# A change to a kernel

A Trainium2 kernel in Tile. Each change is traced through the code before it is run; then its result is given, and at the end why.

## The inputs

From the reference program:

~~~python
D_MODEL = 1024
BATCH = 1
SEQ = 2048
DEPTH = 1
CHUNK = 64
EXPAND = 2
E_A = EXPAND * D_MODEL // 2
E_B = EXPAND * D_MODEL // 2
A_GROUPS = 8
A_BLOCK = 128
B_GROUPS = 8
CONV_WIDTH = 31
PLE_DIM = 256
NORM_EPS = 1e-6
LN_EPS = 1e-5
N_IN = 3 * E_A + 3 * E_B + 2 * D_MODEL
SPLIT_IDX = [E_A, 2 * E_A, 3 * E_A, 3 * E_A + E_B, 3 * E_A + 2 * E_B,
             3 * E_A + 3 * E_B, 3 * E_A + 3 * E_B + D_MODEL]
kernel_name = "hybrid_gmlp_conformer_gated_trunk"
_drawn_inputs = setup_inputs
def setup_inputs(seed: int = 0) -> dict:
    key = jax.random.key(seed)
    ks = jax.random.split(key, 20)
    f32 = jnp.float32
    nrm = lambda k, shape, scale: jax.random.normal(k, shape, f32) * scale
    return {
        "x": nrm(ks[0], (BATCH, SEQ, D_MODEL), 1.0),
        "p": nrm(ks[1], (DEPTH, BATCH, SEQ, PLE_DIM), 1.0),
        "norm_g": 1.0 + nrm(ks[2], (DEPTH, D_MODEL), 0.05),
        "w_in": nrm(ks[3], (DEPTH, D_MODEL, N_IN), D_MODEL ** -0.5),
        "b_in": nrm(ks[4], (DEPTH, N_IN), 0.02),
        "a_ln_g": 1.0 + nrm(ks[5], (DEPTH, E_A), 0.05),
        "a_ln_b": nrm(ks[6], (DEPTH, E_A), 0.02),
        "a_ws": nrm(ks[7], (DEPTH, A_GROUPS, A_BLOCK, A_BLOCK), A_BLOCK ** -0.5),
        "a_bs": 1.0 + nrm(ks[8], (DEPTH, A_GROUPS, A_BLOCK), 0.1),
        "b_conv_w": nrm(ks[9], (DEPTH, CONV_WIDTH, E_B), CONV_WIDTH ** -0.5),
        "b_conv_b": nrm(ks[10], (DEPTH, E_B), 0.02),
        "b_gn_g": 1.0 + nrm(ks[11], (DEPTH, E_B), 0.05),
        "b_gn_b": nrm(ks[12], (DEPTH, E_B), 0.02),
        "w_pa": nrm(ks[13], (DEPTH, E_A, D_MODEL), E_A ** -0.5),
        "w_pb": nrm(ks[14], (DEPTH, E_B, D_MODEL), E_B ** -0.5),
        "w_out": nrm(ks[15], (DEPTH, D_MODEL, D_MODEL), D_MODEL ** -0.5),
        "ple_norm_g": 1.0 + nrm(ks[16], (DEPTH, D_MODEL), 0.05),
        "w_ple_gate": nrm(ks[17], (DEPTH, D_MODEL, D_MODEL), D_MODEL ** -0.5),
        "w_ple": nrm(ks[18], (DEPTH, PLE_DIM, D_MODEL), PLE_DIM ** -0.5),
        "final_g": 1.0 + nrm(ks[19], (D_MODEL,), 0.05),
    }
def setup_inputs(seed=0):
    import zlib
    import numpy as np
    out = dict(_drawn_inputs(seed))
    spreads = {}
    factors = {'b_in': 5.833,
     'a_ln_g': 6.916,
     'a_ln_b': 31.952,
     'a_bs': 3.316,
     'b_conv_b': 8.0,
     'b_gn_g': 5.645,
     'b_gn_b': 26.707,
     'ple_norm_g': 25.757}
    for name, (base, spread) in spreads.items():
        noise = np.random.default_rng([zlib.crc32(name.encode()), seed]).standard_normal(out[name].shape)
        drawn = base * np.exp(spread * noise) if base else spread * noise
        out[name] = __import__('jax').numpy.asarray(drawn.astype(out[name].dtype))
    for name, factor in factors.items():
        out[name] = (out[name] * factor).astype(out[name].dtype)
    return out
~~~

## The kernel

This version passes the check below.

~~~python
from contextlib import ExitStack
import concourse.bass as bass
import concourse.tile as tile
from concourse import mybir
from concourse._compat import with_exitstack
F32 = mybir.dt.float32
F32R = mybir.dt.float32r
AF = mybir.ActivationFunctionType
ALU = mybir.AluOpType
PSUM = bass.MemoryType.PSUM
P = 128
S = 2048
D = 1024
KT = D // P
TAPS = 31
HALO = TAPS - 1
PLE_K = 2
T = 512
NB = S // T
NT = T // P
RMS_EPS = 1e-6
LN_EPS = 1e-5
LATENCY, SAME = 130.0, {"dve": 60.0, "act": 60.0}
TABLE, DMA_NS, DMA_RATE = 1283.0, 2000.0, 360.0
WINDOW, GRACE, SWITCH = 1500, 50.0, 100
W = 2 * T
NS = S // W
WARM = 12
AHEAD, PACE = 12.0, (0.35, 0.35, 0.2, 0.65, 0.5)
LAG = (600, 600, 600, 600, 1000)
EARLY = 24
BUFS = {"B": 28, "c": 2, "d": 4, "w": 7, "r": 4, "s": 4, "a": 7, "n": 4}
ORDER = "G0 A0 z0 A1 G1 a0 b0 A2 z1 G2 a1 b1 A3 z2 G3 a2 b2 z3 a3 b3".split()
ORDER = [(o[0], int(o[1])) for o in ORDER]
PARTS = ("T1", "B11", "B22", "B21", "T2", "T3", "T4")
ALL = slice(0, T)
class Plan:
    def __init__(self, tc):
        self.tc = tc
        self.ops = []
        self.seen = {}
        self.rings = {}
        self.far = set()
        self.lag = 0
        self.rank = []
    def add(self, engine, ns, ins, out, *ins_, also=(), table=None):
        me, wait, tiles = len(self.ops), set(), set()
        aps = [(a, False) for a in ins_ if hasattr(a, "offset")] + [(a, True) for a in (out, *also)]
        for a, writes in aps:
            if a.space not in (bass.MemoryType.SB, PSUM) and a.name not in self.far:
                continue
            row = a.ap[0][0]
            first = a.offset % row
            last = first + sum(step * (n - 1) for step, n in a.ap[1:])
            past = self.seen.get(a.name)
            if past is None:
                past = self.seen[a.name] = []
                t = a.tensor
                self.rings.setdefault(t.tag, (t.tag_meta.bufs, []))[1].append(a.name)
            tiles.add(a.name)
            whole = a.space == PSUM
            over = [op for f, l, op, w in past if (w or writes) and (whole or (f <= last and first <= l))]
            wait.update(over)
            if writes:
                past[:] = [p for p in past if not (first <= p[0] and p[1] <= last)]
            past.append((first, last, me, writes))
        wait.discard(me)
        self.ops.append((engine, ns, ins, wait, tiles, table))
        self.rank.append(me + self.lag)
    def fix_order(self):
        ops, seq = self.ops, self.schedule()
        last = {}
        for i in seq:
            engine, many = ops[i][0], ops[i][2]
            for ins in many if isinstance(many, list) else [many]:
                if engine in last:
                    info = mybir.DependencyInfo(mybir.DependencyClass.NoSync, mybir.DependencyReason.DATA)
                    self.tc.add_manual_dep(ins.ins, last[engine], info, reason="plan")
                last[engine] = ins.ins.name
    def schedule(self):
        ops, rank = self.ops, self.rank
        n = len(ops)
        by_rank = sorted(range(n), key=lambda i: rank[i])
        users = [[] for _ in range(n)]
        left = [len(op[3]) for op in ops]
        for i, op in enumerate(ops):
            for p in op[3]:
                users[p].append(i)
        ring_of = {t: tag for tag, (_, ts) in self.rings.items() for t in ts}
        place = {t: k for _, ts in self.rings.values() for k, t in enumerate(ts)}
        uses = {}
        for op in ops:
            for t in op[4]:
                uses[t] = uses.get(t, 0) + 1
        opened = {tag: 0 for tag in self.rings}
        freed = {tag: [] for tag in self.rings}
        begun, last_use = set(), {}
        done = [0.0] * n
        cand = {e: set() for e in ("pe", "dve", "act", "dma")}
        ready = [0.0] * n
        for i in range(n):
            if not left[i]:
                cand[ops[i][0]].add(i)
        free = dict.fromkeys(cand, 0.0)
        table, order, oldest, gone = None, [], 0, [False] * n
        def slot(i):
            at = 0.0
            for t in ops[i][4]:
                if t in begun:
                    continue
                tag = ring_of[t]
                bufs = self.rings[tag][0]
                k = place[t]
                if opened[tag] != k:
                    return None
                if k >= bufs:
                    if len(freed[tag]) <= k - bufs:
                        return None
                    at = max(at, sorted(freed[tag])[k - bufs])
            return at
        while len(order) < n:
            while gone[by_rank[oldest]]:
                oldest += 1
            best = None
            for e, c in cand.items():
                picks = []
                for i in c:
                    if rank[i] > rank[by_rank[oldest]] + WINDOW:
                        continue
                    at = slot(i)
                    if at is not None:
                        picks.append((max(free[e], ready[i], at), i))
                if not picks:
                    continue
                t0 = min(picks)[0]
                near = [(t, i) for t, i in picks if t <= t0 + GRACE]
                start, i = min(near, key=lambda p: rank[p[1]] + (0 if ops[p[1]][5] in (None, table) else SWITCH))
                if best is None or start < best[0]:
                    best = (start, e, i)
            start, e, i = best
            ns = ops[i][1]
            if ops[i][5] not in (None, table) or isinstance(ops[i][2], list) and len(ops[i][2]) > 1:
                table = ops[i][5]
                ns += TABLE
            free[e] = start + ns
            done[i] = start + ns + (DMA_NS if e == "dma" else 0.0)
            cand[e].remove(i)
            gone[i] = True
            order.append(i)
            for t in ops[i][4]:
                if t not in begun:
                    begun.add(t)
                    opened[ring_of[t]] += 1
                uses[t] -= 1
                last_use[t] = max(last_use.get(t, 0.0), done[i] + LATENCY)
                if not uses[t]:
                    freed[ring_of[t]].append(last_use[t])
            for u in users[i]:
                same = ops[u][0] == e
                ready[u] = max(ready[u], done[i] + (SAME.get(e, 0.0) if same else LATENCY))
                left[u] -= 1
                if not left[u]:
                    cand[ops[u][0]].add(u)
        return order
class Sup:
    def __init__(self, s):
        self.s = s
        self.tok = slice(s * W, (s + 1) * W)
        self.at, self.raw, self.bv = {}, None, {}
        self.gu, self.sz, self.sg, self.hc = {}, {}, {}, {}
class Block:
    def __init__(self, i):
        self.i, self.s, self.h = i, i // 2, slice(i % 2 * T, i % 2 * T + T)
        self.tok = slice(i * T, (i + 1) * T)
        self.r = None
@with_exitstack
def hybrid_trunk_kernel(
    ctx, tc, x, xT, pT, w_s, w_v, w_pa, w_pa2, w_pb, w_pb2, w_out, w_pg, w_ple, wsT, bs, vecs, b_in, b_v, conv_w, consts, outT
):
    nc = tc.nc
    pe = nc.tensor
    cst = ctx.enter_context(tc.tile_pool(name="cst", bufs=1))
    sb = ctx.enter_context(tc.tile_pool(name="sb", bufs=1))
    psp = ctx.enter_context(tc.tile_pool(name="psp", bufs=1, space=PSUM))
    far = ctx.enter_context(tc.tile_pool(name="far", bufs=1, space=bass.MemoryType.DRAM))
    plan = Plan(tc)
    def tt(out, a, b, op):
        plan.add("dve", out.free_size() / 0.96 + 152, nc.vector.tensor_tensor(out, a, b, op), out, a, b)
    def stt(out, a, s, b, op0, op1):
        ins = nc.vector.scalar_tensor_tensor(out, a, s, b, op0, op1)
        plan.add("dve", out.free_size() / 0.96 + (152 if isinstance(s, float) else 211), ins, out, a, s, b)
    def ts(out, a, s0, s1, op0, op1=ALU.bypass):
        ins = nc.vector.tensor_scalar(out, a, s0, s1, op0, op1)
        plan.add("dve", out.free_size() / (0.96 if a.space == PSUM or out.free_size() < 256 else 1.92) + 170, ins, out, a, s0, s1)
    def ac(out, a, func, **kw):
        both = func == AF.Ln
        load = [nc.scalar.preload_act_table_set("natural_log_exp_and_others")] if both else []
        ins = nc.scalar.copy(out, a) if func == AF.Copy and not kw else nc.scalar.activation(out, a, func, **kw)
        table = None if func in (AF.Copy, AF.Identity, AF.Square) else AF.Ln if func == AF.Exp else func
        ns = out.free_size() / 1.2 + (163 if a.space == PSUM else 195) + 97 * sum(not isinstance(v, float) for v in kw.values())
        extra = [kw["accum_out"]] if "accum_out" in kw else []
        plan.add("act", ns, load + [ins], out, a, kw.get("bias"), kw.get("scale"), also=extra, table=table)
    def mm(out, lhsT, rhs, start, stop, **kw):
        n = rhs.free_size() / 2.4
        ns = 4 * n + 9 if rhs.dtype == F32 else n + 13.5
        plan.add("pe", ns, pe.matmul(out, lhsT=lhsT, rhs=rhs, start=start, stop=stop, **kw), out, lhsT, rhs)
    def words(a):
        return a.bitcast(F32) if a.dtype == F32R else a
    def dma(out, a):
        ns = 4 * P * out.free_size() / DMA_RATE
        plan.add("dma", ns, nc.sync.dma_start(words(out), words(a)), out, a)
    def memset(out, value):
        plan.add("dve", out.free_size() / 1.92 + 129, nc.vector.memset(out, value), out)
    def ring(tag, shape, dt=F32):
        return sb.tile([P, *shape], dt, name=tag, tag=tag, bufs=BUFS[tag])
    def work(dt=F32):
        return ring("a", [T], dt)
    class Tiles(list):
        pass
    def slots(n, dt=F32R):
        four = [[ring("B", [2, T], dt) for _ in range(n)] for _ in range(KT // 2)]
        out = []
        for i in range(n):
            out.append(Tiles(four[k // 2][i][:, k % 2, :] for k in range(KT)))
            out[i].tiles = [f[i] for f in four]
        return out
    def psum(tag="ps", bufs=6):
        return psp.tile([P, T], F32, name=tag, tag=tag, bufs=bufs)
    def dram(name, shape):
        t = far.tile([P, *shape], F32, name=name, tag=name)
        plan.far.add(t.name if hasattr(t, "name") else t[:].name)
        return t
    zero = work(F32R)
    memset(words(zero), 0.0)
    for _ in range(WARM):
        ps = psum()
        mm(ps, zero[:, :P], zero, True, True)
    eps = cst.tile([P, 2], F32, name="eps")
    memset(eps[:, 0:1], RMS_EPS)
    memset(eps[:, 1:2], LN_EPS)
    vec = cst.tile([P, 8, KT], F32, name="vec")
    g_x, g_aln, b_aln, b_cv, g_gn, b_gn, g_pl, g_fi = (vec[:, i, :] for i in range(8))
    half = cst.tile([P, 3, KT], F32, name="half")
    con = cst.tile([P, 2, P], F32, name="con")
    ident, o1024 = con[:, 0, :], con[:, 1, :]
    conr = cst.tile([P, 2, P], F32R, name="conr")
    centre, o128 = conr[:, 0, :], conr[:, 1, :]
    bi = cst.tile([P, 64], F32, name="bi")
    ws = cst.tile([P, KT, P], F32, name="ws")
    bt = cst.tile([P, KT, P], F32, name="bt")
    cw = cst.tile([P, KT, TAPS], F32, name="cw")
    shapes = {"xs": [3, 2 * NT], "bst": [2 * NT, 2, 6], "mv": [2 * NT, 2], "vs": [3, 2 * NT]}
    small = {k: cst.tile([P, *v], F32, name=k) for k, v in shapes.items()}
    def load_vectors():
        dma(vec, vecs)
    def load_constants():
        for i, g in enumerate((g_pl, g_fi)):
            ts(half[:, i, :], g, -0.5, None, ALU.mult)
        ts(half[:, 2, :], b_aln, float(D), None, ALU.mult)
        dma(con, consts[:, 0:2, :])
    def load_more_constants():
        con2 = work()[:, : 2 * P].rearrange("p (c i) -> p c i", i=P)
        dma(con2, consts[:, 2:4, :])
        ac(conr, con2, AF.Copy)
        dma(bi, b_in)
        dma(cw, conv_w)
        none = work()[:, : KT * HALO].rearrange("p (g i) -> p g i", i=HALO)
        memset(none, 0.0)
        dma(glu[:, :, :HALO], none)
    def setup_mixer():
        dma(ws, wsT)
        dma(bt, bs.partition_broadcast(P))
        memset(ws[64:128, :, 0:64], 0.0)
        for c in range(2):
            ps = psum()
            mm(ps, o1024, ws[:, 4 * c : 4 * c + 4, :], True, True)
            pv = ps.rearrange("p (g i) -> p g i", i=P)
            for j in range(4):
                g = 4 * c + j
                stt(bt[:, g, :], pv[:, j, :], half[:, 2, g : g + 1], bt[:, g, :], ALU.mult, ALU.add)
    kept_w = {}
    ple = dram("ple", [KT, S])
    part_a = dram("part_a", [KT, S])
    glu = dram("glu", [KT, HALO + S])
    far_of = [{k: dram(f"{k}{s}", [KT, W]) for k in ("V", "ya", "yb", "ga", "gb", "zb")} for s in range(NS)]
    for k in ("ya", "yb"):
        far_of[1][k + "sum"] = dram(k + "sum", [KT // 2, 4, T])
    far_of[1]["m"] = dram("m", [KT, W])
    def split(hi, lo, src):
        ac(hi, src, AF.Copy)
        tt(lo, src, words(hi), ALU.subtract)
    def load_w(w, n, keep=False, stay=False, use=True):
        shape = list(w.shape[1:])[1:]
        if stay:
            hi, lo = (ring("B", [2, T], F32R).rearrange("p c (k i) -> p (c k) i", i=P) for _ in range(2))
        else:
            hi, lo = ring("w", shape, F32R), ring("w", shape, F32R)
        kept = kept_w.get((w.name, n))
        if kept and use:
            for t, d in zip((hi, lo), kept):
                dma(t, d)
            return hi, lo
        raw = ring("r", shape)
        dma(raw, w[n])
        split(hi, lo, raw)
        if keep:
            kept = kept_w[w.name, n] = [dram(f"{w.name}_{n}{p}", shape) for p in "hl"]
            for t, d in zip((hi, lo), kept):
                dma(d, t)
        return hi, lo
    def load_units(s, w, pairs, keep=True):
        got = [[] for _ in pairs]
        if (w.name, pairs[0], 0) in kept_w:
            for i in range(7):
                for n, g in zip(pairs, got):
                    g.append(ring("w", [2, KT // 2, P], F32R))
                    dma(g[i], kept_w[w.name, n, i])
            return got
        src = []
        for n in pairs:
            raw = [ring("r", [2, T]) for _ in range(2)]
            for i in range(2):
                dma(raw[i], w[n, i].rearrange("p (c i) -> p c i", i=T))
            a21, a11, a22, a12 = raw[0][:, 0, :], raw[0][:, 1, :], raw[1][:, 0, :], raw[1][:, 1, :]
            src.append({"a21": a21, "a11": a11, "a22": a22, "a12": a12})
        def total(out, a, b):
            for q in src:
                q[out] = ring("s", [T])
                tt(q[out], q[a], q[b], ALU.add)
        total("s1", "a21", "a22")
        total("s2", "a11", "s1")
        for i, name in enumerate(("s1", "a11", "s4", "a12", "s2", "s3", "a22")):
            if name == "s4":
                total("s4", "a12", "s2")
            if name == "s3":
                total("s3", "a11", "a21")
            for n, q, g in zip(pairs, src, got):
                t = ring("w", [2, KT // 2, P], F32R)
                flat = t.rearrange("p c k i -> p c (k i)")
                split(flat[:, 0, :], flat[:, 1, :], q[name])
                g.append(t)
                if keep:
                    d = kept_w[w.name, n, i] = dram(f"{w.name}{n}_{i}", [2, KT // 2, P])
                    dma(d, t)
        return got
    def product(w, xh, xl, h=ALL):
        hi, lo = w
        ps = psum()[:, h]
        most = list(range(KT - 2))
        order = [(a, k) for k in most for a in "hm"] + [("l", k) for k in most] + [(a, k) for k in (KT - 2, KT - 1) for a in "hml"]
        for j, (a, k) in enumerate(order):
            mm(ps, (lo if a == "l" else hi)[:, k, :], (xl if a == "m" else xh)[k][:, h], j == 0, j == 3 * KT - 1)
        return ps
    def part(ps, w, x, start):
        n = KT // 2
        order = [(a, k) for k in range(n) for a in "hm"] + [("l", k) for k in range(n)]
        for j, (a, k) in enumerate(order):
            wk, xk = w[:, int(a == "l"), k, :], x[int(a == "m")][k]
            mm(ps, wk, xk, start and j == 0, j == 3 * n - 1, skip_group_check=True)
    def parts_of_unit(w, X):
        s1, a11, s4, a12, s2, s3, a22 = w
        e = psum()
        part(e, s1, X["T1"], True)
        p5 = work()
        ac(p5, e, AF.Copy, scale=-1.0)
        yield
        a = psum()
        part(a, a11, X["B11"], True)
        b = psum()
        ac(b, a, AF.Copy, scale=-1.0)
        yield
        part(e, s4, X["B22"], False)
        yield
        part(a, a12, X["B21"], False)
        yield
        part(b, s2, X["T2"], False)
        u2 = work()
        ac(u2, b, AF.Copy)
        tt(u2, e, u2, ALU.subtract)
        yield
        part(b, s3, X["T3"], False)
        tt(p5, b, p5, ALU.add)
        yield
        part(b, a22, X["T4"], False)
        return {(0, 0): a, (0, 1): u2, (1, 0): b, (1, 1): p5}
    def units(ws, X):
        todo, out = [parts_of_unit(w, X) for w in ws], {}
        while len(out) < len(ws):
            for i, u in enumerate(todo):
                try:
                    next(u)
                except StopIteration as end:
                    out[i] = end.value
        return [out[i] for i in range(len(ws))]
    def unit(w, X):
        return units([w], X)[0]
    def activated(got, func, n0):
        out = {}
        for (q, h), src in got.items():
            dst = src if src.space != PSUM else work()
            ac(dst, src, func, bias=bi[:, n0 + q : n0 + q + 1])
            out[q, h] = dst
        return out
    def rsqrt(v, e, out, h=ALL, t=None, y=None):
        if t is None:
            t, y = work()[:, h], work()[:, h]
        ac(t, v, AF.Ln, bias=eps[:, e : e + 1])
        ac(y, t, AF.Exp, scale=-0.5)
        ac(t, y, AF.Square)
        stt(t, v, (RMS_EPS, LN_EPS)[e], t, ALU.add, ALU.mult)
        stt(out, t, 3.0, y, ALU.subtract, ALU.mult)
    def rsqrt_small(v, e, out, tmp):
        ac(tmp, v, AF.Ln, bias=eps[:, e : e + 1])
        ac(out, tmp, AF.Exp, scale=-0.5)
        tt(tmp, out, out, ALU.mult)
        stt(tmp, v, (RMS_EPS, LN_EPS)[e], tmp, ALU.add, ALU.mult)
        stt(out, tmp, 3.0, out, ALU.subtract, ALU.mult)
        ts(out, out, -0.5, None, ALU.mult)
    def add_square(acc, src, first, sq):
        if first:
            ac(acc, src, AF.Square)
            return
        ac(sq, src, AF.Square)
        tt(acc, acc, sq, ALU.add)
    def p_split(i):
        b = blocks[i]
        b.ph, b.pl = (ring("d", [PLE_K, T], F32R) for _ in range(2))
        for k in range(PLE_K):
            p = work()
            dma(p, pT[:, k, b.tok])
            split(b.ph[:, k, :], b.pl[:, k, :], p)
    def st_ple(i, c, w):
        hi, lo = w
        b = blocks[i]
        for j in range(4):
            ps = psum()
            for k in range(PLE_K):
                wh, wl = hi[:, 2 * j + k, :], lo[:, 2 * j + k, :]
                mm(ps, wh, b.ph[:, k, :], k == 0, False)
                mm(ps, wh, b.pl[:, k, :], False, False)
                mm(ps, wl, b.ph[:, k, :], False, k == PLE_K - 1)
            t = work()
            ac(t, ps, AF.Copy)
            dma(ple[:, 4 * c + j, b.tok], t)
    def x_square(b, t):
        b.xs = small["xs"]
        xt = ring("r", [D])
        dma(xt, x[b.s * W + t * P : b.s * W + (t + 1) * P, :])
        ac(xt, xt, AF.Square, accum_out=b.xs[:, 0, t : t + 1])
    def x_rms(b, h):
        c = slice(h * NT, h * NT + NT)
        v, r, tmp = (b.xs[:, i, c] for i in range(3))
        ts(v, v, 1.0 / D, None, ALU.mult)
        rsqrt_small(v, 0, r, tmp)
    def x_spread(b, h):
        if h == 1:
            b.rx = ring("r", [2, T])
        ps, dg = psum(), work()
        for t in range(NT):
            r = b.xs[:, 1, h * NT + t : h * NT + t + 1]
            ts(dg[:, t * P : (t + 1) * P], ident, r, float(D), ALU.mult, ALU.mult)
        mm(ps, o1024, dg, True, True)
        ac(b.rx[:, h, :], ps, AF.Copy)
    def put(b, name, k, src):
        hi, lo = b.at[name]
        split(hi[k], lo[k], src)
    def x_raw(b, k):
        if k == 0:
            b.raw = slots(2)
        hi, lo = b.raw
        for kt in (k, 4 + k):
            xt = work()
            dma(xt, xT[:, kt, b.tok.start + T : b.tok.stop])
            ac(hi[kt], xt, AF.Copy, scale=g_x[:, kt : kt + 1])
            stt(lo[kt], xt, g_x[:, kt : kt + 1], words(hi[kt]), ALU.mult, ALU.subtract)
    def x_quarters(b, k):
        names = ("B11", "B21", "T1", "T2", "T3", "T4", "B22")
        for n in names:
            if k % 2 == 0:
                two = [ring("B", [2, T], F32R) for _ in range(2)]
                for hl, t in zip(b.at.setdefault(n, ([], [])), two):
                    hl.extend(t[:, i, :] for i in range(2))
        x1, x2 = (ring("r", [2, T]) for _ in range(2))
        for xt, kt in ((x1, k), (x2, 4 + k)):
            dma(xt, xT[:, kt, b.tok].rearrange("p (c i) -> p c i", i=T))
            stt(xt, xt, g_x[:, kt : kt + 1], b.rx, ALU.mult, ALU.mult)
        b11, b12, b21, b22 = x1[:, 0, :], x1[:, 1, :], x2[:, 0, :], x2[:, 1, :]
        put(b, "B11", k, b11)
        put(b, "B21", k, b21)
        tt(b11, b11, b12, ALU.subtract)
        put(b, "T1", k, b11)
        tt(b11, b22, b11, ALU.add)
        put(b, "T2", k, b11)
        tt(b12, b12, b22, ALU.subtract)
        put(b, "T3", k, b12)
        tt(b21, b21, b11, ALU.subtract)
        put(b, "T4", k, b21)
        put(b, "B22", k, b22)
    def st_v(b, h, j, w):
        c, kk = divmod(j, 4)
        hi, lo = w
        if kk == 0:
            b.vps, b.bst = [psum() for _ in range(NT)], small["bst"]
            if h == 1:
                b.bv[c] = ring("s", [T])
                dma(b.bv[c], b_v[c * T : (c + 1) * T].partition_broadcast(P))
        for k in range(2):
            kt = kk + 4 * k
            two = [x[kt] for x in b.raw] if h == 1 else [x[kk] for x in b.at[f"B{k + 1}1"]]
            for t in range(NT):
                hs, ls = (a[:, t * P : (t + 1) * P] for a in two)
                mm(b.vps[t], hs, hi[:, k, :], kt == 0, False)
                mm(b.vps[t], ls, hi[:, k, :], False, False)
                mm(b.vps[t], hs, lo[:, k, :], False, kt == KT - 1)
        if kk == 3:
            for t in range(NT):
                v = work()
                if h == 1:
                    r = b.xs[:, 1, h * NT + t : h * NT + t + 1]
                    stt(v, b.vps[t], r, b.bv[c], ALU.mult, ALU.add)
                else:
                    tt(v, b.vps[t], b.bv[c], ALU.add)
                ac(v, v, AF.Gelu_apprx_tanh)
                st = b.bst[:, h * NT + t, c, :]
                plan.add("dve", 682, nc.vector.bn_stats(st, v), st, v)
                dma(far_of[b.s]["V"][:, h * NT + t, c * T : (c + 1) * T], v)
    def v_rms(b):
        b.mv = mv = small["mv"]
        b.vs = s = small["vs"]
        for t in range(2 * NT):
            plan.add("dve", 80, nc.vector.bn_aggr(mv[:, t, :], b.bst[:, t]), mv[:, t, :], b.bst[:, t])
        ts(s[:, 0, :], mv[:, :, 1], 1.0, None, ALU.mult)
        rsqrt_small(s[:, 0, :], 1, s[:, 1, :], s[:, 2, :])
        stt(s[:, 2, :], mv[:, :, 0], -1.0, s[:, 1, :], ALU.mult, ALU.mult)
    def v_group(b, g):
        v = ring("r", [2 * NT, P])
        dma(v, far_of[b.s]["V"][:, :, g * P : (g + 1) * P])
        for t in range(2 * NT):
            ac(v[:, t, :], v[:, t, :], AF.Identity, scale=b.vs[:, 1, t : t + 1], bias=b.vs[:, 2, t : t + 1])
        return v
    def put_y(y, b, name, g, h):
        dma(far_of[b.s][name][:, g, h * T : (h + 1) * T], y)
    def st_u(b, j, w):
        b.gu[j] = activated(unit(w, b.at), AF.Gelu_apprx_tanh, 2 * j)
    def st_za(b, j, w):
        vs = [v_group(b, 2 * j + q) for q in range(2)]
        sz = activated(unit(w, b.at), AF.Silu, 16 + 2 * j)
        gu = b.gu.pop(j)
        for (q, h), z in sz.items():
            g = 2 * j + q
            pm = psum()
            for t in range(NT):
                mm(pm[:, t * P : (t + 1) * P], vs[q][:, h * NT + t, :], ws[:, g, :], t == 0, True, skip_group_check=True)
            u = gu[q, h]
            tt(z, z, u, ALU.mult)
            y3, p3 = (a.rearrange("p (t i) -> p t i", i=P) for a in (u, pm))
            stt(y3, p3, g_aln[:, g : g + 1], bt[:, g : g + 1, :].broadcast_to([P, NT, P]), ALU.mult, ALU.add)
            tt(u, u, z, ALU.mult)
            put_y(u, b, "ya", g, h)
    def st_keep(b, j, w, func, n0, name):
        keep_unit(b, j, unit(w, b.at), func, n0, name)
    def keep_unit(b, j, got, func, n0, name):
        for (q, h), t in activated(got, func, n0 + 2 * j).items():
            dma(far_of[b.s][name][:, 2 * j + q, h * T : (h + 1) * T], t)
        done.add((name, b.s, j))
    def st_gate(b, j, w):
        b.sg[j] = activated(unit(w, b.at), AF.Sigmoid, 32 + 2 * j)
    def st_ab(b, j, w):
        got, sg = unit(w, b.at), b.sg.pop(j)
        for (q, h), src in got.items():
            g = 2 * j + q
            t = sg[q, h]
            stt(t, src, bi[:, 24 + g : 25 + g], t, ALU.add, ALU.mult)
            at = HALO + b.s * W + h * T
            dma(glu[:, g, at : at + T], t)
        for q in range(2):
            conv(b, 2 * j + q)
    behind = []
    done = {None}
    def more(n=10**6):
        for i in range(n):
            if not behind or behind[0][1] not in done:
                return i
            behind.pop(0)[0]()
        return n
    def conv(b, g):
        a, hcs = [], []
        def load():
            hc = ring("c", [HALO + W])
            hcs.append(hc)
            dma(hc, glu[:, g, b.s * W : b.s * W + W + HALO])
        def tap(j):
            def go():
                plan.lag = LAG[pace.now]
                if j == 0:
                    a.extend(ring("d", [W]) for _ in range(2))
                src, dst, s = hcs[0][:, j : j + W], a[j % 2], cw[:, g, j : j + 1]
                if j == 0:
                    ac(dst, src, AF.Identity, bias=b_cv[:, g : g + 1], scale=s)
                elif j == 1:
                    ac(dst, src, AF.Copy, scale=s)
                else:
                    stt(dst, src, s, dst, ALU.mult, ALU.add)
                plan.lag = 0
            return go
        def mean():
            tt(a[0], a[0], a[1], ALU.add)
        def centred(h):
            c, sq = (t[:, h * T : (h + 1) * T] for t in a)
            hi, lo = ring("n", [T], F32R), ring("n", [T], F32R)
            split(hi, lo, c)
            xc = centred.xc = psum("pq", 2)
            mm(xc, centre, hi, True, False)
            mm(xc, centre, lo, False, True)
            ac(sq, xc, AF.Square)
            hi, lo = ring("n", [T], F32R), ring("n", [T], F32R)
            split(hi, lo, sq)
            var = centred.var = psum("pq", 2)
            mm(var, o128, hi, True, False)
            mm(var, o128, lo, False, True)
        def sums():
            plan.lag = LAG[pace.now]
            y_sums(b, "yb", g - KT // 2)
            plan.lag = 0
        def finish_b(h):
            y, t = (t[:, h * T : (h + 1) * T] for t in a)
            rsqrt(centred.var, 1, y, t=t, y=y)
            stt(y, centred.xc, -0.5, y, ALU.mult, ALU.mult)
            ac(y, y, AF.Silu, bias=b_gn[:, g : g + 1], scale=g_gn[:, g : g + 1])
            z = ring("n", [T])
            dma(z, far_of[b.s]["zb"][:, g, h * T : (h + 1) * T])
            tt(z, y, z, ALU.mult)
            put_y(z, b, "yb", g, h)
        behind.insert(max(0, len(behind) - EARLY), (load, None))
        behind.extend([(f, None) for f in [tap(j) for j in range(TAPS)] + [mean]])
        for h in range(2):
            behind.extend([(lambda h=h: centred(h), None), (lambda h=h: finish_b(h), ("zb", b.s, g // 2))])
        if b.s and g >= KT // 2:
            behind.append((sums, None))
    def y_sums(b, name, k):
        x1, x2 = (ring("r" if name == "ya" else "d", [2, T]) for _ in range(2))
        for t, kt in ((x1, k), (x2, 4 + k)):
            dma(t, far_of[b.s][name][:, kt, :].rearrange("p (c i) -> p c i", i=T))
        b11, b12, b21, b22 = x1[:, 0, :], x1[:, 1, :], x2[:, 0, :], x2[:, 1, :]
        tt(b11, b11, b12, ALU.subtract)
        tt(b12, b12, b22, ALU.subtract)
        tt(b22, b22, b11, ALU.add)
        tt(b21, b21, b22, ALU.subtract)
        for i, t in enumerate((x1, x2)):
            dma(far_of[b.s][name + "sum"][:, k, 2 * i : 2 * i + 2, :], t)
    def split_load(hi, lo, src):
        t = ring("d", [2, T])
        dma(t, src)
        split(hi, lo, t)
    def y_part(b, name, part):
        b.y = {} if not hasattr(b, "y") else b.y
        sums = {"T1": 0, "T3": 1, "T4": 2, "T2": 3}
        for k in (0, 2):
            if part in sums:
                src = far_of[b.s][name + "sum"][:, k : k + 2, sums[part], :]
            else:
                kt, h = 4 * (part[1] == "2") + k, T * (part[2] == "2")
                src = far_of[b.s][name][:, kt : kt + 2, h : h + T]
            two = [ring("B", [2, T], F32R) for _ in range(2)]
            split_load(*two, src)
            for hl, t in zip(b.y.setdefault((name, part), ([], [])), two):
                hl.extend(t[:, i, :] for i in range(2))
    def y_parts(b, name):
        for p in PARTS:
            y_part(b, name, p)
    def found(b, name):
        return {p: b.y[name, p] for p in PARTS}
    def gate_tile(b, name, n):
        t = work()
        dma(t, far_of[b.s][name][:, n, b.h])
        return t
    def y_load(b, name):
        b.y = {} if not hasattr(b, "y") else b.y
        b.y[name] = hi, lo = slots(2)
        for k in range(KT):
            t = work()
            dma(t, far_of[b.s][name][:, k, b.h])
            split(hi[k], lo[k], t)
    def st_pa(b, n, w):
        t = gate_tile(b, "ga", n)
        tt(t, product(w, *b.y["ya"]), t, ALU.mult)
        dma(part_a[:, n, b.tok], t)
    def st_pa2(b, js, ws):
        for j, got in zip(js, units(ws, found(b, "ya"))):
            for (q, h), src in got.items():
                n, i = 2 * j + q, blocks[2 * b.s + h]
                t = gate_tile(i, "ga", n)
                tt(t, src, t, ALU.mult)
                dma(part_a[:, n, i.tok], t)
    def m_load(b):
        b.mh, b.ml = slots(2)
        for k in (0, 2, 4):
            split_load(b.mh.tiles[k // 2], b.ml.tiles[k // 2], far_of[b.s]["m"][:, k : k + 2, b.h])
    def st_pb(b, n, w):
        if n == 0:
            b.mh, b.ml = slots(2)
        t, m = gate_tile(b, "gb", n), work()
        dma(m, part_a[:, n, b.tok])
        tt(t, product(w, *b.y["yb"]), t, ALU.mult)
        tt(t, m, t, ALU.add)
        split(b.mh[n], b.ml[n], t)
    def st_pb2(b, js, ws):
        for j, got in zip(js, units(ws, found(b, "yb"))):
            for q, h in ((0, 1), (1, 1), (0, 0), (1, 0)):
                src, n, i = got[q, h], 2 * j + q, blocks[2 * b.s + h]
                t, m = gate_tile(i, "gb", n), work()
                dma(m, part_a[:, n, i.tok])
                tt(t, src, t, ALU.mult)
                tt(t, m, t, ALU.add)
                if n < 6:
                    dma(far_of[b.s]["m"][:, n, i.h], t)
                else:
                    split(i.mh[n], i.ml[n], t)
    def st_out(b, n, w, h=ALL, first=None):
        first = n == 0 if first is None else first
        xt = work()[:, h]
        dma(xt, xT[:, n, b.i * T + h.start : b.i * T + h.stop])
        if first and h.start == 0:
            (b.X,) = slots(1, F32)
            b.xnh, b.xnl = slots(2)
            b.ss, b.r = ring("s", [T]), None
        x1 = b.X[n][:, h]
        tt(x1, product(w, b.mh, b.ml, h), xt, ALU.add)
        add_square(b.ss[:, h], x1, first, xt)
    def rms(b, h=ALL, bank=("ps", 6)):
        if b.r is None:
            b.r = ring("s", [T])
        ps = psum(*bank)[:, h]
        mm(ps, o1024, b.ss[:, h], True, True)
        rsqrt(ps, 0, b.r[:, h], h)
    def x1_norm(b, k, h=ALL):
        t = work()[:, h]
        stt(t, b.X[k][:, h], half[:, 0, k : k + 1], b.r[:, h], ALU.mult, ALU.mult)
        split(b.xnh[k][:, h], b.xnl[k][:, h], t)
    def st_pgate(b, n, w, h=ALL, p=None):
        first = n == 0
        if p is None:
            p = work()
            dma(p, ple[:, n, b.tok])
        s = work()[:, h]
        ac(s, product(w, b.xnh, b.xnl, h), AF.Sigmoid)
        x2 = b.X[n][:, h]
        tt(s, s, p, ALU.mult)
        tt(x2, x2, s, ALU.add)
        add_square(b.ss[:, h], x2, first, s)
    def finish(b, k, h=ALL):
        o = b.X[k][:, h]
        stt(o, o, half[:, 1, k : k + 1], b.r[:, h], ALU.mult, ALU.mult)
        if k % 2:
            dma(outT[:, k - 1 : k + 1, b.i * T + h.start : b.i * T + h.stop], b.X.tiles[k // 2][:, :, h])
    blocks = [Block(i) for i in range(NB)]
    sups = [Sup(s) for s in range(NS)]
    seq = []
    def do(f, *a):
        seq.append((0.0, None, lambda w: f(*a)))
    def std(w, n, f, *a):
        b = a[0]
        late = w in (w_out, w_pg)
        keep, use = late and b.i == 0, not (late and b.s)
        seq.append((5.5, lambda: load_w(w, n, keep, use=use), lambda got: f(*a, got)))
    def two(b, n0, j, f, *more):
        seq.append((19.1, lambda: load_units(b.s, w_s, [n0 // 2 + j])[0], lambda got: f(b, j, got, *more)))
    def pair(load, run):
        seq.append((19.1, load, run))
        seq.append((19.1, None, lambda w: None))
    def mix(products, rest):
        n = len(products) - 2
        for j, p in enumerate(products):
            std(*p)
            for r in rest[max(0, j - 1) * len(rest) // n : j * len(rest) // n]:
                do(*r)
    def v_items(b, h):
        return [(w_v, j, st_v, b, h, j) for j in range(8)]
    def ple_of(i, c, w):
        if w:
            ple_w[c] = w
        st_ple(i, c, ple_w[c])
    ple_w = {}
    def front(b, first, then):
        def G(j):
            two(b, 32, j, st_gate)
            two(b, 24, j, st_ab)
        def A(j):
            two(b, 0, j, st_u)
            two(b, 16, j, st_za)
        def zb(j):
            two(b, 40, j, st_keep, AF.Silu, 40, "zb")
        def ga(j):
            two(b, 48, j, st_keep, AF.Sigmoid, 48, "ga")
        def gb(j):
            two(b, 56, j, st_keep, AF.Sigmoid, 56, "gb")
        square = [(x_square, b, t) for t in range(2 * NT)]
        rms, spread = ([(f, b, h) for h in range(2)] for f in (x_rms, x_spread))
        quarters = [(x_quarters, b, k) for k in range(4)]
        if first:
            beside = [square[4:6], square[6:], rms[1:], [], square[:2] + spread[1:], square[2:4], rms[:1] + [(p_split, 0)], [(p_split, 1)]]
            for j, v in enumerate(v_items(b, 1)):
                if j < 4:
                    do(x_raw, b, j)
                if j == 1:
                    do(load_constants)
                std(*v)
                for e in beside[j]:
                    do(*e)
            do(load_more_constants)
            for j in range(2 * NB):
                i, c = divmod(j, 2)
                seq.append((5.5, (lambda c=c: load_w(w_ple, c)) if i == 0 else None, lambda got, i=i, c=c: ple_of(i, c, got)))
                if j == 0:
                    do(*spread[0])
                if c:
                    do(*quarters[i])
                    if i + 2 < NB:
                        do(p_split, i + 2)
            for j in range(8):
                seq.append((5.5, lambda j=j: load_w(w_v, j, True), lambda got, j=j: st_v(b, 0, j, got)))
            do(setup_mixer)
        else:
            for j, v in enumerate(v_items(b, 1)):
                std(*v)
                if j == 0:
                    do(*spread[0])
                if j >= 4:
                    do(*quarters[j - 4])
            mix(v_items(b, 0), [])
        do(v_rms, b)
        if not first:
            do(pace, 3)
        for f, j in ORDER:
            if (f, j) == ORDER[-1]:
                do(*then)
            dict(G=G, A=A, z=zb, a=ga, b=gb)[f](j)
            if not first and (f, j) in (("z", 1), ("z", 2)):
                do(y_sums, b, "ya", 2 * j - 2)
                do(y_sums, b, "ya", 2 * j - 1)
    def part_a_of(s, rest):
        both = blocks[2 * s : 2 * s + 2]
        for j in range(KT):
            us = 11.0
            seq.append((us, lambda j=j: load_w(w_pa, j), lambda got, j=j: [st_pa(i, j, got) for i in both]))
            for r in rest[j * len(rest) // KT : (j + 1) * len(rest) // KT]:
                do(*r)
    def part_a_of2(b, rest0, rest1):
        for js, rest in (([0, 1], rest0), ([2, 3], rest1)):
            for r in rest:
                do(*r)
            if js[0] == 0:
                pair(lambda js=js: load_units(b.s, w_pa2, js, False), lambda ws, js=js: st_pa2(b, js, ws))
            else:
                pair(lambda js=js: load_units(b.s, w_pa2, js, False), lambda ws, js=js: st_pa2(b, js, ws))
    def back(s, then):
        b, i1, i0 = sups[s], *blocks[2 * s : 2 * s + 2]
        if s == 0:
            i0, i1 = i1, i0
            for n in range(KT):
                std(w_pb, n, st_pb, i0, n)
                if n == 4:
                    do(y_load, i1, "yb")
            for n in range(KT):
                std(w_pb, n, st_pb, i1, n)
        else:
            pair(lambda: load_units(s, w_pb2, [0, 1], False), lambda ws: st_pb2(b, [0, 1], ws))
            for j in (2, 3):
                if j == 3:
                    do(m_load, i0)
                    do(m_load, i1)
                seq.append((19.1, lambda j=j: load_units(s, w_pb2, [j], False), lambda ws, j=j: st_pb2(b, [j], ws)))
        for n in range(KT):
            std(w_out, n, st_out, i0, n)
        mix([(w_out, n, st_out, i1, n) for n in range(KT)], [(rms, i0)] + [(x1_norm, i0, k) for k in range(KT)])
        mix([(w_pg, n, st_pgate, i0, n) for n in range(KT)], [(rms, i1)] + [(x1_norm, i1, k) for k in range(KT)])
        rest = [(rms, i0)] + [(finish, i0, k) for k in range(KT)]
        if then:
            mix([(w_pg, n, st_pgate, i1, n) for n in range(KT)], then[:3] + rest + then[3:4])
            return [(rms, i1, ALL, ("pq", 2))] + [(finish, i1, k) for k in range(KT)] + then[4:]
        held = {}
        def last(n, h):
            def run(w):
                held[n] = w or held[n]
                if n % 2 == 0 and w:
                    held["p"] = ring("d", [2, T])
                    dma(held["p"], ple[:, n : n + 2, i1.tok])
                p = held.setdefault((n, "p"), held["p"][:, n % 2, :])
                st_pgate(i1, n, held[n], h, p[:, h])
            return run
        halves = [slice(0, T // 2), slice(T // 2, T)]
        for n in range(KT):
            seq.append((2.9, lambda n=n: load_w(w_pg, n, stay=n < 6, use=False), last(n, halves[0])))
            if n == 2:
                do(rms, i0)
        rest = [(finish, i0, k) for k in range(KT)]
        rest[4:4] = [(rms, i1, halves[0])]
        for n in range(KT):
            seq.append((2.9, None, last(n, halves[1])))
            for r in rest[n * len(rest) // KT : (n + 1) * len(rest) // KT]:
                do(*r)
        do(rms, i1, halves[1])
        for h in halves:
            for k in range(KT):
                do(finish, i1, k, h)
    def y_both(s, name):
        for i in blocks[2 * s : 2 * s + 2]:
            y_load(i, name)
    def pace(i):
        pace.now = i
    pace(0)
    do(load_vectors)
    front(sups[0], True, (y_both, 0, "ya"))
    b = sups[1]
    early = [(x_square, b, t) for t in (4, 5, 6, 7)] + [(x_rms, b, 1)] + [(x_raw, b, k) for k in range(4)]
    do(pace, 1)
    part_a_of(0, early + [(x_square, b, t) for t in range(4)] + [(x_rms, b, 0), (x_spread, b, 1)])
    do(pace, 2)
    front(sups[1], False, (y_load, blocks[0], "yb"))
    do(pace, 4)
    rest = back(0, [(y_part, sups[1], "ya", p) for p in PARTS])
    part_a_of2(sups[1], rest, [(lambda: more(),), (y_parts, sups[1], "yb")])
    back(1, [])
    got, ahead, at = {}, 0, 0.0
    due = 0.0
    for j, (us, load, run) in enumerate(seq):
        while ahead < len(seq) and (ahead <= j or at < (AHEAD if j > 12 else 6.0)):
            n, ld, _ = seq[ahead]
            if callable(ld):
                got[ahead] = ld()
            elif ld == "same":
                got[ahead] = next(got[k] for k in range(ahead - 1, -1, -1) if k in got)
            at += n
            ahead += 1
        run(got.get(j))
        at -= us
        due += us * PACE[pace.now]
        due -= more(int(due))
        if not behind:
            due = 0.0
    plan.fix_order()
def kernel(**inputs):
    import numpy as np
    import concourse.bacc as bacc
    from concourse.bass_utils import run_bass_kernel_spmd
    def arr(name):
        return np.asarray(inputs[name])
    def wtiles(w):
        k, n = w.shape
        return w.reshape(k // P, P, n // P, P).transpose(2, 1, 0, 3)
    def cols(v):
        return v.reshape(-1, P).T
    x = arr("x")[0]
    p = arr("p")[0, 0]
    w_in = arr("w_in")[0]
    names = ["norm_g", "a_ln_g", "a_ln_b", "b_conv_b", "b_gn_g", "b_gn_b", "ple_norm_g"]
    eye = np.eye(P, dtype=np.float32)
    one = np.ones((P, P), np.float32)
    def pairs(w):
        n = w.shape[1] // P // 2
        w = w.reshape(2, 4, P, n, 2, P).transpose(3, 0, 2, 4, 1, 5)[:, :, :, ::-1]
        return w.reshape(n, 2, P, D)
    arrays = {
        "x": x,
        "xT": x.reshape(S, KT, P).transpose(2, 1, 0),
        "pT": p.reshape(S, PLE_K, P).transpose(2, 1, 0),
        "w_s": pairs(w_in),
        "w_v": w_in[:, D : 2 * D].reshape(2, 4, P, 2, 512).transpose(3, 1, 2, 0, 4).reshape(8, P, 2, 512),
        "w_pa": wtiles(arr("w_pa")[0]),
        "w_pa2": pairs(arr("w_pa")[0]),
        "w_pb": wtiles(arr("w_pb")[0]),
        "w_pb2": pairs(arr("w_pb")[0]),
        "w_out": wtiles(arr("w_out")[0]),
        "w_pg": wtiles(arr("w_ple_gate")[0]),
        "w_ple": arr("w_ple")[0].reshape(2, P, 2, 4, P).transpose(2, 1, 3, 0, 4).reshape(2, P, 8, P),
        "wsT": arr("a_ws")[0].transpose(2, 0, 1),
        "bs": arr("a_bs")[0],
        "vecs": np.stack([cols(arr(n)[0]) for n in names] + [cols(arr("final_g"))], axis=1),
        "b_in": cols(arr("b_in")[0]),
        "b_v": arr("b_in")[0, D : 2 * D],
        "conv_w": arr("b_conv_w")[0].reshape(TAPS, KT, P).transpose(2, 1, 0),
        "consts": np.stack([eye, one / D, eye - one / P, one / P], axis=1),
    }
    arrays = {k: np.ascontiguousarray(v) for k, v in arrays.items()}
    nc = bacc.Bacc("TRN2", target_bir_lowering=False, num_devices=1, dynamic_dma_scratch_size=1024)
    args = [
        nc.dram_tensor(k, v.shape, mybir.dt.from_np(v.dtype), kind="ExternalInput").ap() for k, v in arrays.items()
    ]
    args.append(nc.dram_tensor("outT", (P, KT, S), F32, kind="ExternalOutput").ap())
    with tile.TileContext(nc) as tc:
        hybrid_trunk_kernel(tc, *args)
    r = run_bass_kernel_spmd(nc, [arrays], core_ids=[0])
    return r.results[0]["outT"].transpose(2, 1, 0).reshape(1, S, D)
~~~

## The check

Each version is built for the chip and then run in the instruction-level simulator with its race detector on. The run must end, and the outputs must be finite and agree with the reference within bounds. A version can fail by a data race, a semaphore race, a deadlock, NaN or inf, wrong values, a read of memory that it has not written, or a refusal by the build. The simulator fills memory that was never written with NaN and refuses most reads of bytes that still belong to an earlier tile. Tile gives a tile its slot at its first write; tiles of one tag take their slots in the order in which the code first writes them, while other ready work may be reordered; a deadlock over slots is found when the kernel is built.

## Change 1, to the kernel above

~~~diff
--- before.py
+++ after.py
@@ -455,7 +455,7 @@
     def x_spread(b, h):
         if h == 1:
             b.rx = ring("r", [2, T])
-        ps, dg = psum(), work()
+        ps, dg = psum("pq", 2), work()
         for t in range(NT):
             r = b.xs[:, 1, h * NT + t : h * NT + t + 1]
             ts(dg[:, t * P : (t + 1) * P], ident, r, float(D), ALU.mult, ALU.mult)
@@ -480,7 +480,10 @@
                 two = [ring("B", [2, T], F32R) for _ in range(2)]
                 for hl, t in zip(b.at.setdefault(n, ([], [])), two):
                     hl.extend(t[:, i, :] for i in range(2))
-        x1, x2 = (ring("r", [2, T]) for _ in range(2))
+        if b.s == 0 and k % 2:
+            x1, x2 = (ring("c", [HALO + W])[:, :W].rearrange("p (c i) -> p c i", i=T) for _ in range(2))
+        else:
+            x1, x2 = (ring("r", [2, T]) for _ in range(2))
         for xt, kt in ((x1, k), (x2, 4 + k)):
             dma(xt, xT[:, kt, b.tok].rearrange("p (c i) -> p c i", i=T))
             stt(xt, xt, g_x[:, kt : kt + 1], b.rx, ALU.mult, ALU.mult)
@@ -798,7 +801,7 @@
         rms, spread = ([(f, b, h) for h in range(2)] for f in (x_rms, x_spread))
         quarters = [(x_quarters, b, k) for k in range(4)]
         if first:
-            beside = [square[4:6], square[6:], rms[1:], [], square[:2] + spread[1:], square[2:4], rms[:1] + [(p_split, 0)], [(p_split, 1)]]
+            beside = [[], square[4:6], square[6:] + rms[1:], [], square[:2] + spread[1:], square[2:4], rms[:1] + [(p_split, 0)], [(p_split, 1)]]
             for j, v in enumerate(v_items(b, 1)):
                 if j < 4:
                     do(x_raw, b, j)
@@ -811,7 +814,7 @@
             for j in range(2 * NB):
                 i, c = divmod(j, 2)
                 seq.append((5.5, (lambda c=c: load_w(w_ple, c)) if i == 0 else None, lambda got, i=i, c=c: ple_of(i, c, got)))
-                if j == 0:
+                if j == 1:
                     do(*spread[0])
                 if c:
                     do(*quarters[i])
@@ -924,7 +927,7 @@
     got, ahead, at = {}, 0, 0.0
     due = 0.0
     for j, (us, load, run) in enumerate(seq):
-        while ahead < len(seq) and (ahead <= j or at < (AHEAD if j > 12 else 6.0)):
+        while ahead < len(seq) and (ahead <= j or at < (AHEAD if j > 12 else 5.0)):
             n, ld, _ = seq[ahead]
             if callable(ld):
                 got[ahead] = ld()
~~~

### Trace

1. Hunks in diff order.
 - `x_spread`: its PSUM tile moves from tag "ps" (6 banks) to tag "pq" (2 banks), for both sups and both halves.
 - `x_quarters`: for s == 0 and k = 1, 3, x1 and x2 come from tag "c" (2 slots of 1054 fp32), cut to 1024 and viewed [P, 2, 512]. Otherwise tag "r" as before.
 - `beside`: squares 4 and 5 move to v item 1; squares 6 and 7 join `rms[1:]` at item 2.
 - The ple loop: `spread[0]` moves from j == 0 to j == 1.
 - The prefetch limit for j ≤ 12 falls from 6.0 to 5.0.

2. PSUM budget. The tag "pq" was already made as `psum("pq", 2)` in `centred`, with the same [P, 512] fp32 shape. Six plus two is eight banks of 2 KiB, which is all the Trainium skill's PSUM page gives. The output of `mm(ps, o1024, dg, True, True)` is 512 columns, one bank. It is start and stop in one matmul, so no group shares its bits. ScalarE reads it afterwards into rx. Operands remain legal.

3. Does "pq" jam in sup 0? Both of its spreads run before the first `st_ab`, hence before any `conv` enters `behind`. Spread 1 takes one bank, is copied and freed; spread 0 the same. The four `vps` banks of item 4 stay in "ps" and no longer compete. No holder exists that could block either.

4. Does "pq" jam in sup 1? `x_spread(b, 1)` sits in `part_a_of(0, ...)` and `x_spread(b, 0)` after v item 0 of the second front, while sup-0 convolutions are still in `behind`. Each `centred(h)` opens xc and var, both banks, and `finish_b(h)` reads them last. A spread can fall between the two closures, so its ps waits for a release made by code that comes later. Would `finish_b` need anything queued behind the spread?
 - Its gate is `("zb", b.s, g // 2)`. For s = 0 all four z units ran within the first front, so `more` never stops on it here.
 - Its y and t are slices of the "d" tiles already open. z is a "n" tile: the four hi/lo tiles before it are freed by the matmuls of `centred`. It uses no "r", "a", "w" or "ps" tile.
 - rx, a "r" tile, is first written by the copy after ps, so later "r" tiles wait behind it. None of those feeds `finish_b`.
 - The distance is short: pace 1 gives 11.0 * 0.35 = 3.85 closures an item, pace 2 gives 5.5 * 0.2 = 1.1. An item is tens of operations, below WINDOW = 1500. The 600 lag on the taps also fits inside it.

 The order that `schedule` builds can thus put the DVE and ACT work of `finish_b` ahead of the spread's matmul, and no cycle remains.

5. The other case: centred lies wholly earlier, but its taps are lagged. The spread's ps must open after xc and var, so it waits for those taps. They need hc (tag "c", from glu written in the first front) and two "d" tiles freed by earlier convolutions. All of these are upstream. This costs time only. Sup-1 convolutions, whose `finish_b` can really stop on the sup-1 "zb", are created after both sup-1 spreads.

6. The "c" tiles. `ring("c", [HALO + W])` has the same shape as in `conv`: 30 + 1024 = 1054, so the slot size does not grow. `[:, :W]` gives 1024 columns, and the rearrange with i = 512 gives [P, 2, 512], matching both the DMA source and `b.rx`. The four slices x1[:, 0, :] and the rest have 512 columns each. Columns 1024 to 1053 are neither written nor read through these tiles. Partition step is one row of the tile, and later dims step 512 and 1.

7. Slots of "c" by hand: k = 1 opens tiles 0 and 1, k = 3 opens 2 and 3. Tile 2 needs tile 0 or tile 1 freed, whose last readers lie in the k = 1 `put(b, "B21"...)` to `put(b, "B22"...)` chain. Those puts write the "B" tiles opened at k = 0, for odd k uses the other half of each. At k = 2 another 14 "B" tiles open: 14 + 14 = 28, which is BUFS["B"]. The 8 tiles of `b.raw` must be gone; their last use is v item 7 of half 1, already earlier in code. The first `conv` load of "c" comes during the gate units, after k = 3. No holder of "c" waits on a later "c".

8. Slots of "r" (4). rx stays from spread 1 at item 4 through quarter 3. Even k adds x1 and x2, for three. One raw weight tile is the fourth: late in the ple loop the w_v loads run ahead and w holds 4 ple tiles + 2 + 1, so one raw may wait for its lo slot. That slot comes from the ple matmuls, which use no "r". Odd k now takes none from "r", so pressure falls.

9. Is rx complete before its first reader? `quarters[i]` is called for c = 1, so quarter 0 is at j = 1. In the loop body `if j == 1: do(*spread[0])` stands above `if c:`. rx[:, 1, :] was written at item 4, rx[:, 0, :] now just before. `spread[0]` reads xs row 1 columns 0 to 3, from `rms[:1]` at item 6 after squares 0 to 3 at items 4 and 5. Closed by the line order.

10. The moved squares. `x_rms(b, 1)` reads xs[:, 0, 4:8]. Squares 4, 5 run at item 1, squares 6, 7 at item 2 directly before it in the same list. The first reader of xs[:, 1, 4:8] is `st_v` at kk == 3, item 3. `b.xs` is also set by then. eps is filled by the memsets at the top.

11. Prefetch limit 5.0. At at = 0 one 5.5 load is taken, then it stops; formerly two. `ahead <= j` still forces each item's own load before `run(got.get(j))`, so no handle is None. Loads in this stretch read only inputs, so no data order shifts.

12. Weighing. Every moved producer still precedes its first consumer, shapes match and bank and slot totals hold. The riskiest new access is the sup-1 spread's "pq" bank held by a convolution in flight; it is closed by `finish_b` using only "d" and "n" tiles with its sup-0 "zb" gate met. A slot deadlock is the residual risk. The forecast is a pass.

Verdict before the run: it passes the check (chance of passing: 88 in 100).

### Result

The version passed the check. It also gave the right result on a Trainium2 chip.

## Why change 1 passed

A near version read memory that it had not written, or went out of bounds:

~~~text
RuntimeError: Attempt to read data for sbuf tensor r_396 (id: 72) accessed memory that's potentially conflicting with
  - r_390 (line 215, id: 70)
~~~

From that version to this one:

~~~diff
--- before.py
+++ after.py
@@ -815,5 +815,5 @@
                 i, c = divmod(j, 2)
                 seq.append((5.5, (lambda c=c: load_w(w_ple, c)) if i == 0 else None, lambda got, i=i, c=c: ple_of(i, c, got)))
-                if j == 2:
+                if j == 1:
                     do(*spread[0])
                 if c:
~~~

In `x_quarters`, `stt(xt, xt, g_x[:, kt : kt + 1], b.rx, ALU.mult, ALU.mult)` reads both halves of `b.rx`. `x_spread(b, 1)` makes that tile, but its `ac(b.rx[:, h, :], ps, AF.Copy)` fills only half 1. Half 0 needs `x_spread(b, 0)`, that is `spread[0]`. In the ple loop quarter 0 runs at j = 1, since `if c:` holds there with i = 0. The changed `if j == 1:` stands above `if c:`, so half 0 is written immediately before its first reader.

The near version had `if j == 2:`. Quarter 0 then ran one trip earlier than the write of half 0. The slot had been taken by the write of half 1, and the other half still held an earlier "r" tile. The message fits: `r_396` is likely `rx`, and `r_390` the earlier tile in that slot. The rule, that most reads of bytes that still belong to an earlier tile are refused, is the check's, and the message shows one such refusal. That the half was unwritten follows from the code.

The other edits keep their order too: squares 4 to 7 precede `rms[1:]`, and "pq" adds no bank to the eight.

The trace in hindsight. The forecast was right. Step 9 decided it: quarter 0 at j = 1, `spread[0]` above `if c:` in the same trip, and xs columns 0 to 3 ready from `rms[:1]`. Recounted: 6 + 2 banks, 14 + 14 = 28 "B" tiles, 11.0 * 0.35 = 3.85 and 5.5 * 0.2 = 1.1 closures. Steps 4, 5 and 8 argued from the planner's order without running its schedule; the pass settles their open doubt, a slot deadlock on "pq", "c" or "r". Step 12 ranked the "pq" bank as riskiest, while the near version broke at the access of step 9.

To carry over. When a step that fills one half of a tile is moved inside a loop, find the first trip whose reader takes the whole tile and check that both half-writes stand before it, down to the order of the `if` lines within that trip.
